# A change to a kernel

A Trainium2 kernel in Tile. Each change is traced through the code before it is run; then its result is given, and at the end why.

## The inputs

From the reference program:

~~~python
D_MODEL = 2048
BATCH = 1
SEQ = 256
DEPTH = 2
N_MIXERS = 2
CHUNK = 128
GMLP_EXPAND = 2
GMLP_WIDTH = GMLP_EXPAND * D_MODEL
GMLP_GROUPS = 16
GMLP_GROUP_DIM = GMLP_WIDTH // GMLP_GROUPS
SB_HEAD_DIM = 128
SB_HEADS = D_MODEL // SB_HEAD_DIM
SB_WIDTH = SB_HEADS * SB_HEAD_DIM
Q_BLOCK = 128
N_A = (DEPTH + 1) // 2
N_B = DEPTH // 2
EPS = 1e-6
kernel_name = "hybrid_gmlp_stickbreaking_trunk"
_drawn_inputs = setup_inputs
def setup_inputs(seed: int = 0) -> dict:
    key = jax.random.key(seed)
    ks = jax.random.split(key, 12)
    f32 = jnp.float32
    x = jax.random.normal(ks[0], (BATCH, SEQ, D_MODEL), f32)
    norm_g = 1.0 + 0.02 * jax.random.normal(ks[1], (DEPTH, D_MODEL), f32)
    a_w_in = jax.random.normal(ks[2], (N_A, D_MODEL, 3 * GMLP_WIDTH), f32) * D_MODEL ** -0.5
    a_v_norm_g = 1.0 + 0.02 * jax.random.normal(ks[3], (N_A, GMLP_WIDTH), f32)
    a_w_s = jax.random.normal(ks[4], (N_A, GMLP_GROUPS, CHUNK, CHUNK), f32) * (0.5 * CHUNK ** -0.5)
    a_b_s = 1.0 + 0.1 * jax.random.normal(ks[5], (N_A, GMLP_GROUPS, CHUNK), f32)
    a_w_out = jax.random.normal(ks[6], (N_A, GMLP_WIDTH, D_MODEL), f32) * GMLP_WIDTH ** -0.5
    b_w_in = jax.random.normal(ks[7], (N_B, D_MODEL, 4 * SB_WIDTH), f32) * D_MODEL ** -0.5
    b_w_out = jax.random.normal(ks[8], (N_B, SB_WIDTH, D_MODEL), f32) * SB_WIDTH ** -0.5
    final_g = 1.0 + 0.02 * jax.random.normal(ks[9], (D_MODEL,), f32)
    return {"x": x, "norm_g": norm_g, "a_w_in": a_w_in, "a_v_norm_g": a_v_norm_g,
            "a_w_s": a_w_s, "a_b_s": a_b_s, "a_w_out": a_w_out,
            "b_w_in": b_w_in, "b_w_out": b_w_out, "final_g": final_g}
def setup_inputs(seed=0):
    import zlib
    import numpy as np
    out = dict(_drawn_inputs(seed))
    spreads = {}
    factors = {'norm_g': 3.383, 'a_v_norm_g': 8.0, 'final_g': 2.786}
    for name, (base, spread) in spreads.items():
        noise = np.random.default_rng([zlib.crc32(name.encode()), seed]).standard_normal(out[name].shape)
        drawn = base * np.exp(spread * noise) if base else spread * noise
        out[name] = __import__('jax').numpy.asarray(drawn.astype(out[name].dtype))
    for name, factor in factors.items():
        out[name] = (out[name] * factor).astype(out[name].dtype)
    return out
~~~

## The kernel

This version passes the check below. Parts that the changes do not touch are left out, as marked.

~~~python
from contextlib import ExitStack
import concourse.bass as bass
import concourse.tile as tile
from concourse import mybir
from concourse.masks import make_identity
from concourse._compat import with_exitstack
F32 = mybir.dt.float32
F32R = mybir.dt.float32r
BF16 = mybir.dt.bfloat16
AF = mybir.ActivationFunctionType
ALU = mybir.AluOpType
P = 128
EPS = 1e-6
NEVER = -1e30
# ... lines 15 to 24 stand in the diff
                 a_w_out, b_w_in, b_w_out, final_g, out):
    nc = tc.nc
    PSUM = bass.MemoryType.PSUM
    NT, D = x.shape[1], x.shape[2]
    S = NT * P
    W = a_w_out.shape[0]
    G = wst.shape[1]
    GD = W // G
    H = D // P
    KD = D // P
    NC = D // CB
    NV = W // CB
    TPB = CB // P
    GPB = CB // GD
    QS = float(P) ** -0.5
    const = ctx.enter_context(tc.tile_pool(name="const", bufs=1))
    big = ctx.enter_context(tc.tile_pool(name="big", bufs=1))
    wraw = ctx.enter_context(tc.tile_pool(name="wraw", bufs=3))
    wspl = ctx.enter_context(tc.tile_pool(name="wspl", bufs=5))
    sraw = ctx.enter_context(tc.tile_pool(name="sraw", bufs=1))
    jk = ctx.enter_context(tc.tile_pool(name="jk", bufs=2))
    ps_acc = ctx.enter_context(tc.tile_pool(name="ps_acc", bufs=5, space=PSUM))
    ps_ms = ctx.enter_context(tc.tile_pool(name="ps_ms", bufs=3, space=PSUM))
    ident = const.tile([P, P], F32, name="ident")
    make_identity(nc, ident)
    half = const.tile([P, NT], F32, name="half")
    nc.vector.memset(half, -0.5)
    tbl = const.tile([P, NT], F32, name="tbl")
    nc.scalar.activation(tbl, half, AF.Gelu_apprx_tanh)
    warm = jk.tile([P, CB], BF16, tag="junk", bufs=1, name="warm")
# ... lines 55 to 58 left out
    NG = 2 * KD
    cols = const.tile([P, NG + G], F32, name="cols")
    nc.scalar.dma_start(cols, gcols)
    ssq = const.tile([P, NT, 3, NV], F32, name="ssq")
    def f(ap):
        return ap.bitcast(F32)
    def rstd(idx, nparts, n, name):
        tot = const.tile([P, NT], F32, name=f"{name}_tot")
        nc.vector.tensor_reduce(tot, ssq[:, :, idx, 0:nparts], axis=mybir.AxisListType.X, op=ALU.add)
        ms = const.tile([P, NT], F32, name=f"{name}_ms")
        nc.vector.tensor_scalar(ms, tot, 1.0 / n, EPS, op0=ALU.mult, op1=ALU.add)
        r = const.tile([P, NT], F32, name=f"{name}_r")
        nc.gpsimd.tensor_tensor(r, ms, half, op=ALU.pow)
        return r
    def squares(h, c, layer, n):
        for t in range(NT):
            junk = jk.tile([P, CB], BF16, tag="junk", bufs=1, name=f"junk{layer}_{c}_{t}")
            nc.scalar.activation(junk[:, 0:n], h[:, t, c * CB:c * CB + n], AF.Square,
                                 accum_out=ssq[:, t, layer, c:c + 1])
    low = [None]
    def cut(raw, n, name, by=2):
        hi = wspl.tile([P, 2, CB], F32R, tag="hi", name=f"{name}_hi")
        lo = wspl.tile([P, 2, CB], F32R, tag="lo", name=f"{name}_lo")
        for i in range(0, n, by):
            sl = slice(i, min(i + by, n))
            nc.scalar.copy(hi[:, sl], raw[:, sl])
            low[0] = nc.vector.tensor_sub(lo[:, sl], raw[:, sl], f(hi[:, sl]))
# ... lines 86 to 90 left out
    class Left:
        def __init__(self, hi, lo):
            self.hi, self.lo, self.s, self.ks = hi, lo, [], 0
        def part(self, k, t):
            sl = slice(t * P, (t + 1) * P)
            return self.hi[:, k, sl], self.lo[:, k, sl]
        def sums(self, ks, out, name):
            for k0 in range(0, ks, 4):
                n = min(4, ks - k0)
                full = []
                for i in range(2):
                    sl = slice(i * ks + k0, i * ks + k0 + n)
                    fl = sraw.tile([P, 4, S], F32, tag=f"b1{i + 1}_1", name=f"{name}_full{i}{k0}")
                    nc.vector.tensor_add(fl[:, 0:n], f(self.hi[:, sl, :]), f(self.lo[:, sl, :]))
                    full.append(fl)
                a11, a12 = full[0][:, 0:n, 0:P], full[1][:, 0:n, 0:P]
                a21, a22 = full[0][:, 0:n, P:S], full[1][:, 0:n, P:S]
                sm = [sraw.tile([P, 2, 4, P], F32, tag=f"b2{i + 1}_1", name=f"{name}_sm{i}{k0}") for i in range(2)]
                s1, s2, s3, s4 = sm[0][:, 0, 0:n], sm[0][:, 1, 0:n], sm[1][:, 0, 0:n], sm[1][:, 1, 0:n]
                nc.vector.tensor_sub(s1, a21, a22)
                nc.vector.tensor_sub(s3, a21, a11)
                nc.vector.tensor_sub(s2, a11, s1)
                nc.vector.tensor_sub(s4, a12, s2)
                for i, si in enumerate((s1, s2, s3, s4)):
                    o = out[:, :, i, k0:k0 + n]
                    nc.scalar.copy(o[:, 0], si)
                    nc.vector.tensor_sub(o[:, 1], si, f(o[:, 0]))
            self.s, self.ks = [out], ks
        def fifth(self, out, name):
            full = jk.tile([P, 2, S], F32, tag="sg0", bufs=1, name=f"{name}_full")
            sm = jk.tile([P, 4, P], F32, tag="sg1", bufs=1, name=f"{name}_sm")
            for i in range(2):
                for t in range(NT):
                    hi, lo = self.part(HALVES[i][4], t)
                    nc.vector.tensor_add(full[:, i, t * P:(t + 1) * P], f(hi), f(lo))
            a11, a12, a21, a22 = full[:, 0, 0:P], full[:, 1, 0:P], full[:, 0, P:S], full[:, 1, P:S]
            nc.vector.tensor_sub(sm[:, 0], a21, a22)
            nc.vector.tensor_sub(sm[:, 1], a11, sm[:, 0])
            nc.vector.tensor_sub(sm[:, 2], a21, a11)
            nc.vector.tensor_sub(sm[:, 3], a12, sm[:, 1])
            nc.scalar.copy(out[:, 0, :, 0], sm)
            nc.vector.tensor_sub(out[:, 1, :, 0], sm, f(out[:, 0, :, 0]))
            self.s.append(out)
        def sums_of(self, y, ks, out, name):
            a11, a12 = y[0][:, :, 0:P], y[1][:, :, 0:P]
            a21, a22 = y[0][:, :, P:S], y[1][:, :, P:S]
            s13, s24 = (jk.tile([P, ks, P], F32, tag=f"sg{i}", bufs=1, name=f"{name}_{i}") for i in range(2))
            def split(i, si):
                o = out[:, :, i, 0:ks]
                nc.scalar.copy(o[:, 0], si)
                nc.vector.tensor_sub(o[:, 1], si, f(o[:, 0]))
            nc.vector.tensor_sub(s13, a21, a22)
            nc.vector.tensor_sub(s24, a11, s13)
            split(0, s13)
            split(1, s24)
            nc.vector.tensor_sub(s13, a21, a11)
            nc.vector.tensor_sub(s24, a12, s24)
            split(2, s13)
            split(3, s24)
            self.s, self.ks = [out], ks
        def sum_part(self, i, k):
            o = self.s[k // 4]
            return o[:, 0, i, k % 4, :], o[:, 1, i, k % 4, :]
    queue, wait = [], [0]
    def tick(n):
        wait[0] -= n
        if wait[0] <= 0 and queue:
            wait[0], work = queue.pop(0)
            work()
    def drain():
        while queue:
            queue.pop(0)[1]()
    NOSYNC = mybir.DependencyInfo(mybir.DependencyClass.NoSync, mybir.DependencyReason.DATA)
# ... lines 164 to 177 stand in the diff
            self.groups = [(k, min(2, ks - k)) for k in range(0, ks, 2)]
        def bank(self, nm):
            return ps_acc.tile([P, CB], F32, tag="acc", name=f"{self.name}_{nm}")
        def load(self, i, j):
            tiles = []
# ... lines 183 to 191 stand in the diff
            for g, (k, n) in list(enumerate(self.groups))[2:]:
                raw = wraw.tile([P, 2, CB], F32, tag="raw", name=f"{self.name}_b1{j}_{g}")
                load(raw[:, 0:n], self.src(HALVES[1][k], n, j))
                tiles.append(raw[:, 0:n])
        def block(self, b, part, acc, nm, first=False):
            for g, (k0, n) in enumerate(self.groups):
                hi, lo = cut(b[g], n, f"{self.name}_{nm}{g}")
                for kk in range(n):
                    k = k0 + kk
                    lh, ll = part(k)
                    terms(acc, lh, ll, hi[:, kk, :], lo[:, kk, :], first and k == 0, k == self.ks - 1)
                tick(1)
                yield
        def minus(self, into, b0, b1):
            for g in range(len(self.groups)):
                nc.vector.tensor_sub(into[g], b0[g], b1[g])
        def plus(self, into, i, j, g0=0):
            for g, (k, n) in list(enumerate(self.groups))[g0:]:
                adds.append(nc.gpsimd.dma_start(into[g], self.src(HALVES[i][k], n, j), accum_op=ALU.add))
        def head(self):
            left = self.left
            self.b11 = self.load(0, 0)
            late = chain and self.name == "v2"
            if not late:
                self.b12 = self.load(0, 1)
            self.a = self.bank("a")
            for g, _ in enumerate(self.block(self.b11, lambda k: left.part(HALVES[0][k], 0), self.a, "p1", True)):
                yield
                if late and g == 0:
                    self.b12 = self.load(0, 1)
            self.b22 = self.load(1, 1)
            self.minus(self.b11, self.b12, self.b11)
            self.plus(self.b12, 1, 1)
            self.e = self.bank("e")
            yield from self.block(self.b11, lambda k: left.sum_part(0, k), self.e, "p5", True)
            self.b21 = self.load(1, 0)
            for g in range(len(self.b22)):
                nc.vector.tensor_add(self.b11[g], self.b22[g], self.b11[g])
            self.plus(self.b11, 1, 1, len(self.b22))
        def body(self, between=lambda: None):
            left = self.left
            b11, b12, b22, b21 = self.b11, self.b12, self.b22, self.b21
            def block(*args):
                for _ in self.block(*args):
                    between()
            a, e = self.a, self.e
            b = self.bank("b")
            nc.scalar.copy(b, a)
            es = jk.tile([P, CB], F32, tag="es", bufs=1, name=f"{self.name}_es")
            nc.scalar.copy(es, e)
            block(b11, lambda k: left.sum_part(1, k), b, "p6")
            c = self.bank("c")
            nc.scalar.copy(c, b)
            self.others(b21, 0)
            block(b21, lambda k: left.part(HALVES[1][k], 0), a, "p2")
            self.last_dve = nc.vector.tensor_add(b, b, es)
            self.others(b22, 1)
            block(b12, lambda k: left.sum_part(2, k), c, "p7")
            d = self.bank("d")
            self.last_act = nc.scalar.copy(d, c)
            self.minus(b11, b21, b11)
            block(b22, lambda k: left.sum_part(3, k), b, "p3")
            block(b11, lambda k: left.part(HALVES[1][k], 1), d, "p4")
            nc.vector.tensor_add(c, c, es)
            self.banks = ((a, d), (b, c))
            if self.mid is not None:
                self.mid(self)
            for _ in self.column(0):
                pass
        def column(self, j):
            left, banks = self.left, self.banks[j]
            for i in range(0, len(self.rest), 2):
                ks = self.rest[i:i + 2]
                raw = wraw.tile([P, 2, CB], F32, tag="raw", name=f"{self.name}_{j}{ks[0]}_raw")
# ... lines 266 to 280 left out
    adds, pending, prior, ex = [], [], [], None
    def run(pair):
        tail = pending.pop() if pending else iter(())
        steps = (3 if len(pair.groups) > 2 else 2) * len(pair.groups)
        n, i = prior.pop() if prior else 0, 0
        def between():
            nonlocal i
            for _ in range((i + 1) * n // steps - i * n // steps if i < steps else 0):
                next(tail, None)
            i += 1
            if i == steps:
                flush(tail)
        for _ in pair.head():
            between()
        pair.body(between)
        pending.append(pair.column(1))
        prior.append(len(pair.rest) // 2)
    def flush(tail=None):
        for _ in tail if tail is not None else (pending.pop() if pending else ()):
            pass
    def product(src, left, ks, name, evac, before=None):
        banks = [ps_acc.tile([P, CB], F32, tag="acc", name=f"{name}_acc{t}") for t in range(NT)]
        for k0 in ks[::2]:
            if before is not None:
                before(k0)
            raw = wraw.tile([P, 2, CB], F32, tag="raw", name=f"{name}_{k0}_raw")
# ... lines 307 to 317 left out
    def columns(w, c0, c1):
        w3 = w.rearrange("(k p) n -> p k n", p=P)
        def src(k0, n, j):
            n0 = (c0, c1)[j]
            return w3[:, k0:k0 + n, n0:n0 + CB]
        return src
# ... lines 324 to 326 left out
    def transposed(pt, get):
        for j in range(2):
            for t in range(NT):
                nc.tensor.transpose(pt[:, j, t * P:(t + 1) * P], get(j, t), ident)
    def home(tag, shape, dtype, name):
        return big.tile(shape, dtype, tag=tag, name=name)
    x_hi = home("x_hi", [P, KD, S], F32R, "x0_hi")
    x_lo = home("x_lo", [P, KD, S], F32R, "x0_lo")
    left = Left(x_hi, x_lo)
    vs_ = [home(f"v{i}", [P, NT, W // 2], F32, f"v{i}") for i in range(2)]
    def v_of(t, c0, n):
        i, c = divmod(c0, W // 2)
        return vs_[i][:, t, c:c + n]
    XC = 4
    raws = ("b11_0", "b12_0", "b22_0", "b21_0")
    w4 = a_w_in.rearrange("(k p) (c n) -> p k c n", p=P, n=CB)
    xr = []
    def load_x(i):
        xr.append(sraw.tile([P, XC, S], F32, tag=raws[i], name=f"xr{i}"))
        if i > 0:
            load(xr[i], xt[:, i * XC:(i + 1) * XC, :])
    hc = []
    def load_h(c):
        hc.append(sraw.tile([P, NT, CB], F32, tag=("b11_1", "b12_1", "b21_1", "b22_1")[c], name=f"h0_{c}"))
        load(hc[c], x[:, :, c * CB:(c + 1) * CB])
    def square(i):
        c, t = divmod(i, NT)
        junk = jk.tile([P, CB], BF16, tag="junk", bufs=1, name=f"junk0_{c}_{t}")
        nc.scalar.activation(junk, hc[c][:, t, :], AF.Square, accum_out=ssq[:, t, 0, c:c + 1])
    def split_x(k):
        g = cols[:, k:k + 1]
        xk = xr[k // XC][:, k % XC, :]
        nc.scalar.activation(x_hi[:, k, :], xk, AF.Identity, scale=g)
        nc.vector.scalar_tensor_tensor(x_lo[:, k, :], xk, g, f(x_hi[:, k, :]), op0=ALU.mult, op1=ALU.subtract)
    def evac_v(b, t, bank):
        vs = v_of(t, b * CB, CB)
        nc.scalar.activation(vs, bank, AF.Gelu_apprx_tanh, scale=r1[:, t:t + 1])
        junk = jk.tile([P, CB], BF16, tag="junk", bufs=1, name=f"junkv{b}_{t}")
        nc.scalar.activation(junk, vs, AF.Square, accum_out=ssq[:, t, 1, b:b + 1])
    banks = [[ps_acc.tile([P, CB], F32, tag="acc", name=f"v0_acc{t}{j}") for t in range(NT)] for j in range(2)]
    beyond = {2: lambda: load_x(1), 3: lambda: load_x(2), 4: lambda: load_h(0), 5: lambda: load_x(3),
              6: lambda: load_h(1), 7: lambda: load_h(2)}
    for k in range(KD // 2):
        raw = wraw.tile([P, 2, CB], F32, tag="raw", name=f"v0_{k}_raw")
        if k == 0:
            load_x(0)
            load(xr[0][:, 0:1, :], xt[:, 0:1, :])
            for j in range(2):
                load(raw[:, j], w4[:, k, NV + j, :])
        else:
            if k < XC:
                load(xr[0][:, k:k + 1, :], xt[:, k:k + 1, :])
            load(raw, w4[:, k, NV:NV + 2, :])
        if k in beyond:
            beyond[k]()
        split_x(k)
        hi, lo = cut(raw, 2, f"v0_{k}", by=1 if k == 0 else 2)
        if k >= 6:
            square(k - 6)
        for j in range(2):
            for t in range(NT):
                lh, ll = left.part(k, t)
# ... lines 389 to 396 stand in the diff
    for i in range(KD // 4):
        for k in range(2):
            split_x(KD // 2 + 2 * i + k)
        if i == KD // 4 - 1:
            r1 = rstd(0, NC, D, "n0")
        next(col)
        if i == 0:
            load_h(3)
# ... lines 405 to 411 stand in the diff
        run(v_pair0(b))
        chain.clear()
    yc = {}
    def make_yT(k2, tile_):
        yc[k2] = tile_
        pt = ps_ms.tile([P, 2, S], F32, tag="ms", name=f"yT{k2}")
        transposed(pt, lambda j, t: v_of(t, (k2 * 2 + j) * P, P))
        nc.scalar.copy(tile_[:, 0], pt)
        nc.vector.tensor_sub(tile_[:, 1], pt, f(tile_[:, 0]))
    def make_yTs(k2, tag, name):
        all_ = home(tag, [P, 4, 2, 2, S], F32R, name)
# ... lines 423 to 442 stand in the diff
            with tc.issue_after(ins_of(pair.last_act)), tc.issue_after(ins_of(pair.last_dve)):
                nc.gpsimd.affine_select(ws, ws, pattern=[[0, GPB], [1, P]], compare_op=ALU.is_ge, fill=0.0,
# ... lines 445 to 451 stand in the diff
                vs = v_of(t, b * CB, CB)
                nc.scalar.activation(vh, vs, AF.Identity, scale=rv[:, t:t + 1])
                nc.vector.scalar_tensor_tensor(vl, vs, rv[:, t:t + 1], f(vh), op0=ALU.mult, op1=ALU.subtract)
                mp = ps_ms.tile([P, CB], F32, tag="ms", name=f"mix{b}_{t}")
                for j in range(GPB):
                    o = mp[:, j * GD:(j + 1) * GD]
                    sl = slice(j * GD, (j + 1) * GD)
# ... lines 459 to 495 stand in the diff
    class YLeft(Left):
        def part(self, k, t):
# ... lines 498 to 515 stand in the diff
        hb[c] = po.tile([P, NT, CB], F32, tag="h", bufs=3, name=f"h{c}")
        nc.sync.dma_start(hb[c], x[:, :, c * CB:(c + 1) * CB])
    def add_h(c, t, bank):
        nc.vector.tensor_add(hb[c][:, t, :], bank, hb[c][:, t, :])
    def done_h(c):
        for t in range(NT):
            junk = jk.tile([P, CB], BF16, tag="junk", bufs=1, name=f"junk2_{c}_{t}")
            nc.scalar.activation(junk, hb[c][:, t, :], AF.Square, accum_out=ssq[:, t, 2, c:c + 1])
        nc.scalar.dma_start(hs[:, :, c * CB:(c + 1) * CB], hb[c])
        for k2 in range(c * TPB // 2, (c + 1) * TPB // 2):
            queue.append((2, lambda k2=k2: make_hT(k2)))
    def make_hT(k2):
        i = k2 // (KD // 4)
        if i not in x1:
            x1[i] = home(f"v{i}", [P, 2, KD // 2, S], F32R, f"x1_{i}")
        pt = ps_ms.tile([P, 2, S], F32, tag="ms", name=f"hT{k2}")
        c, e = divmod(k2, TPB // 2)
        transposed(pt, lambda j, t: hb[c][:, t, (e * 2 + j) * P:(e * 2 + j + 1) * P])
        for j in range(2):
            k = k2 * 2 + j
            g = cols[:, KD + k:KD + k + 1]
            o = x1[i][:, :, k % (KD // 2), :]
            nc.scalar.activation(o[:, 0, :], pt[:, j, :], AF.Identity, scale=g)
            nc.vector.scalar_tensor_tensor(o[:, 1, :], pt[:, j, :], g, f(o[:, 0, :]),
                                           op0=ALU.mult, op1=ALU.subtract)
    def beside_o0(k0):
        if k0 == rest[0]:
            load_hb(0)
            load_hb(1)
        if k0 == rest[12]:
            yl0.ready()
        next(turns, None)
        next(turns, None)
    def turn_y():
        yield from make_yTs(4, "x_hi", "yc1")
        yield from make_yTs(8, "x_lo", "yc2")
        for k2 in (14, 15):
            make_yT(k2, po.tile([P, 2, 2, S], F32R, tag=f"yc3_{k2}", name=f"yc3_{k2}"))
            yield
    turns = turn_y()
    def evac_pair0(pair):
        for j in range(2):
            for t in range(NT):
# ... lines 559 to 565 stand in the diff
        add_h(2 + j, t, bank)
# ... lines 567 to 580 stand in the diff
    p = o_pair(0, None, evac_pair0)
    p.rest = []
    for _ in p.head():
        next(g)
    flush(g)
# ... lines 586 to 605 stand in the diff
        next(tail)
    flush(tail)
    l0.close()
    r2 = rstd(2, NC, D, "n1")
    r2q = const.tile([P, NT], F32, name="r2q")
    nc.vector.tensor_scalar_mul(r2q, r2, QS)
    yf = home("x_hi", [P, H, S], F32, "yf")
    ex = ctx.enter_context(tc.tile_pool(name="ex", bufs=1))
    l1 = ctx.enter_context(ExitStack())
    pd = l1.enter_context(tc.tile_pool(name="pd", bufs=1))
    scr = pd.tile([P, 2, P], F32, tag="az", name="scr")
    nu = pd.tile([P, P], F32R, name="nu")
    nc.gpsimd.memset(scr, -1.0)
    mones = pd.tile([P, P], F32R, name="mones")
    nc.vector.tensor_copy(mones, scr[:, 0, :])
    scr2 = pd.tile([P, P], F32, tag="sh", name="scr2")
    nc.gpsimd.affine_select(scr2, scr[:, 0, :], pattern=[[-1, P]], compare_op=ALU.is_ge, fill=0.0,
# ... lines 623 to 631 left out
    def evac_qk(hg, j, t, bank):
        nm, r = (("q", r2q), ("k", r2))[j]
        sb = parts[nm, t] = jk.tile([P, CB], F32, tag=f"sg{t}", bufs=1, name=f"{nm}{hg}_{t}")
        nc.scalar.activation(sb, bank, AF.Identity, scale=r[:, t:t + 1])
# ... lines 636 to 638 left out
        def turn(k2):
            if j == 0 and k2 == 0:
                parts["s"] = home("x_lo", [P, 6, TPB, P], F32R, f"qks{hg}")
            if k2 == 0:
                parts[nm, "full"] = pd.tile([P, TPB, P], F32, tag=f"{nm}f", name=f"{nm}f{hg}")
            sp, full = parts["s"], parts[nm, "full"]
            if j == 0:
                hi, lo = (sp[:, 2 * i:2 * i + 2].rearrange("p a e t -> p (a e t)")
                          .rearrange("p (e t) -> p e t", t=S) for i in range(2))
            else:
                hi, lo = sp[:, 4], sp[:, 5]
            parts[nm, "of", hg] = full, hi, lo
            pt = ps_ms.tile([P, 2, S], F32, tag="ms", name=f"{nm}Tp{hg}_{k2}")
            transposed(pt, lambda i, t: sbs[t][:, (k2 * 2 + i) * P:(k2 * 2 + i + 1) * P])
            sl = slice(k2 * 2, k2 * 2 + 2)
            n = S if j == 0 else P
            nc.scalar.copy(hi[:, sl, :], pt[:, :, 0:n])
            nc.vector.tensor_sub(lo[:, sl, :], pt[:, :, 0:n], f(hi[:, sl, :]))
            nc.scalar.copy(full[:, sl, :], pt[:, :, P:S])
        for k2 in range(TPB // 2):
            queue.append((1, lambda k2=k2: turn(k2)))
        if j == 1 and hg % 2 == 1:
            heads(hg)
    def evac_v1(hg, t, bank):
        if t == 0:
            vh = pd.tile([P, CB], F32R, tag="vh", bufs=2, name=f"bvh{hg}")
            vl = pd.tile([P, CB], F32R, tag="vl", bufs=2, name=f"bvl{hg}")
# ... lines 666 to 674 left out
    SA = 2 * S
    SB = 2 * P
    def attention(hg, pr):
# ... lines 678 to 703 left out
        nc.scalar.activation(az, az, AF.Ln, bias=1.0)
# ... lines 705 to 710 left out
        sl = pd.tile([P, SA + SB], F32R, tag="sl", name=f"sl{n}")
# ... lines 712 to 727 left out
        al = pd.tile([P, 2, S], F32R, tag="sl", name=f"al{n}")
# ... lines 729 to 745 left out
    def heads(hg):
# ... lines 747 to 751 left out
        for i in range(2 * 2 + 1):
            queue.append((4, lambda: next(it)))
        if hg == H // TPB - 1:
            queue.append((1, gates_next))
    def qk_pair(hg):
        return Pair(columns(b_w_in, hg * CB, D + hg * CB), left1, KD, f"qk{hg}", KS_B,
                    lambda j, t, bank: evac_qk(hg, j, t, bank))
    def v_pair(hg):
        return Pair(columns(b_w_in, 2 * D + hg * CB, 2 * D + (hg + 1) * CB), left1, KD, f"bv{hg}", KS_B,
                    lambda j, t, bank: evac_v1(hg + j, t, bank))
    l2 = ctx.enter_context(ExitStack())
    pe = y_hi = y_lo = None
    gates = {}
    def gates_next():
        nonlocal pe, y_hi, y_lo
        l1.close()
        pe = l2.enter_context(tc.tile_pool(name="pe", bufs=1))
        y_hi = home("x_lo", [P, H, S], F32R, "y_hi")
        y_lo = pe.tile([P, H, S], F32R, name="y_lo")
    def evac_g(hg, t, bank):
        sg = gates[t] = jk.tile([P, CB], F32, tag=f"sg{t}", bufs=1, name=f"bsg{hg}_{t}")
        nc.scalar.activation(sg, bank, AF.Silu, scale=r2[:, t:t + 1])
# ... lines 774 to 776 left out
        def turn(k2):
            pt = ps_ms.tile([P, 2, S], F32, tag="ms", name=f"gT{hg}_{k2}")
            transposed(pt, lambda j, t: sgs[t][:, (k2 * 2 + j) * P:(k2 * 2 + j + 1) * P])
            e0 = hg * TPB + k2 * 2
            sl = slice(e0, e0 + 2)
            nc.vector.tensor_mul(yf[:, sl, :], pt, yf[:, sl, :])
            nc.scalar.copy(y_hi[:, sl, :], yf[:, sl, :])
            nc.vector.tensor_sub(y_lo[:, sl, :], yf[:, sl, :], f(y_hi[:, sl, :]))
        for k2 in range(TPB // 2):
            queue.append((1, lambda k2=k2: turn(k2)))
    p.body()
    pending.append(p.column(1))
    prior.append(len(p.rest) // 2)
    run(v_pair(0))
    run(qk_pair(1))
    run(qk_pair(2))
    run(v_pair(2))
    run(qk_pair(3))
    yl = Left(None, None)
    def in_order(pair):
        chain.append(None)
    for hg in (0, 2):
        run(Pair(columns(b_w_in, 3 * D + hg * CB, 3 * D + (hg + 1) * CB), left1, KD, f"bg{hg}", KS_B,
                 lambda j, t, bank, hg=hg: evac_g(hg + j, t, bank), mid=in_order if hg == 2 else None))
    flush()
    h = gf = None
    sqf = const.tile([P, NT, NC], F32, name="sqf")
    def part_of(t, c):
        return h[:, t, c * CB:(c + 1) * CB]
    def finish(c, t, acc):
        nc.vector.tensor_add(part_of(t, c), acc, part_of(t, c))
# ... lines 808 to 819 stand in the diff
    def beside_f0(k0):
        nonlocal h, gf
        if k0 == 0:
            yl.hi, yl.lo = y_hi, y_lo
        elif k0 == 8:
            drain()
            h = home("v0", [P, NT, D], F32, "h2")
            load_h2(0)
            gf = pe.tile([P, D], F32, name="gf")
# ... lines 829 to 835 stand in the diff
        tot = const.tile([P, 1], F32, name=f"nf_tot{t}")
        nc.vector.tensor_reduce(tot, sqf[:, t, 0:NC - 1], axis=mybir.AxisListType.X, op=ALU.add)
        pre = const.tile([P, 1], F32, name=f"nf_pre{t}")
        nc.vector.tensor_scalar(pre, tot, 1.0 / D, EPS, op0=ALU.mult, op1=ALU.add)
        return pre
    def store(t, pre, acc):
        ms = const.tile([P, 1], F32, name=f"nf_ms{t}")
        nc.vector.tensor_scalar(ms, sqf[:, t, NC - 1:NC], 1.0 / D, pre, op0=ALU.mult, op1=ALU.add)
        r = const.tile([P, 1], F32, name=f"nf_r{t}")
        nc.gpsimd.tensor_tensor(r, ms, half[:, 0:1], op=ALU.pow)
        for c in range(NC):
            hb = part_of(t, c)
            if c in (1, 2):
                nc.scalar.activation(hb, hb, AF.Identity, scale=r)
            elif c < NC - 1:
                nc.vector.tensor_scalar_mul(hb, hb, r)
            else:
                nc.vector.scalar_tensor_tensor(hb, acc, r, gf[:, c * CB:], op0=ALU.mult, op1=ALU.mult)
# ... lines 854 to 881 stand in the diff
        for i, k in enumerate(p.rest):
            hi, lo = last[i // 2]
            lh, ll = yl.part(k, t)
            terms(acc, lh, ll, hi[:, i % 2, :], lo[:, i % 2, :], False, k == p.rest[-1])
        square_f(NC - 1, t, acc)
        store(t, pre[t], acc)
TCKW = {"schedule_with_timeline_sim": True}
_OUT = ((P, 2, 2048), "float32")
def kernel(x, norm_g, a_w_in, a_v_norm_g, a_w_s, a_b_s, a_w_out, b_w_in, b_w_out, final_g):
    import numpy as np
    import concourse.bacc as bacc
    from concourse.bass_utils import run_bass_kernel_spmd
    x, norm_g, a_w_s, a_b_s = (np.asarray(a) for a in (x, norm_g, a_w_s, a_b_s))
    d = x.shape[2]
    laid = {
        "x": x[0].reshape(2, P, d).transpose(1, 0, 2),
# ... lines 898 to 900 left out
        "a_w_in": a_w_in[0], "a_v_norm_g": a_v_norm_g, "a_w_out": a_w_out[0],
# ... lines 902 to 905 left out
    for name, a in laid.items():
        a = np.ascontiguousarray(a)
        arrays[f"in_{name}"] = a
        args.append(nc.dram_tensor(f"in_{name}", a.shape, mybir.dt.from_np(a.dtype), kind="ExternalInput").ap())
    args.append(nc.dram_tensor("out_0", _OUT[0], mybir.dt.from_np(np.dtype(_OUT[1])), kind="ExternalOutput").ap())
# ... lines 911 to 914 left out
~~~

## The check

Each version is built for the chip and then run in the instruction-level simulator with its race detector on. The run must end, and the outputs must be finite and agree with the reference within bounds. A version can fail by a data race, a semaphore race, a deadlock, NaN or inf, wrong values, a read of memory that it has not written, or a refusal by the build. The simulator fills memory that was never written with NaN and refuses most reads of bytes that still belong to an earlier tile. Tile gives a tile its slot at its first write; tiles of one tag take their slots in the order in which the code first writes them, while other ready work may be reordered; a deadlock over slots is found when the kernel is built. The race detector takes semaphore waits and drains, with what follows from them, as order. Queue order serves between TensorE's matmuls and transposes, except in the row-tile case below; on another engine it does not order a compute instruction's write after an earlier compute instruction's read, whatever the distance. It also counts as data races, when nothing orders them, two engines on one PSUM bank and 32-partition quadrant, reads included; two matmuls from different row tiles of one tiling mode into one bank and quadrant; and two Pool instructions in which different Q7 cores both read or both write the same 16 partitions, the cores being counted from each operand's start partition. A wait on an engine's compute instruction covers its earlier compute instructions. Most reads of SBUF or PSUM bytes last written under another tensor's name are refused, padding included.

## Change 1, to the kernel above

~~~diff
--- before.py
+++ after.py
@@ -15,10 +15,10 @@
 CB = 512
 WARM = 9
 KS_A = 4
-KS_GU = 4
+KS_GU = (4, 5, 4, 5, 4, 5, 4, 5)
 KS_B = 5
-KS_O = 4
-KS_F = 4
+KS_O = 5
+KS_F = 5
 HALVES = (0, 1, 2, 3, 8), (4, 5, 6, 7, 9)
 @with_exitstack
 def trunk_kernel(ctx: ExitStack, tc: tile.TileContext, x, xt, gcols, wst, a_w_in, a_v_norm_g,
@@ -164,14 +164,19 @@
     chain = [None]
     def ins_of(x):
         return x.ins if hasattr(x, "ins") else x
-    def load(out, in_):
+    before = [None]
+    def load(out, in_, behind=None):
         ins = ins_of(nc.sync.dma_start(out, in_))
+        if behind and not chain:
+            tc.add_manual_dep(ins, before[0], NOSYNC, reason="order of loads")
+        before[0] = ins.name
         if chain:
             if chain[0] is not None:
                 tc.add_manual_dep(ins, chain[0], NOSYNC, reason="order of loads")
             chain[0] = ins.name
     class Pair:
-        def __init__(self, src, left, nk, name, ks, evac, mid=None):
+        def __init__(self, src, left, nk, name, ks, evac, mid=None, fifth=None):
+            self.fifth = fifth or (lambda j, name: ex.tile([P, 1, CB], F32, tag=f"b1{j + 1}_2", name=name))
             self.src, self.left, self.name, self.ks = src, left, name, ks
             self.evac, self.mid = evac, mid
             self.rest = [k for k in range(nk) if k not in HALVES[0][:ks] + HALVES[1][:ks]]
@@ -183,9 +188,12 @@
             for g, (k, n) in enumerate(self.groups):
                 if i and g >= 2:
                     break
-                raw = (sraw if g < 2 else ex).tile([P, n, CB], F32, tag=f"b{i + 1}{j + 1}_{g}",
-                                                   name=f"{self.name}_b{i}{j}_{g}")
-                load(raw, self.src(HALVES[i][k], n, j))
+                name = f"{self.name}_b{i}{j}_{g}"
+                if g < 2:
+                    raw = sraw.tile([P, n, CB], F32, tag=f"b{i + 1}{j + 1}_{g}", name=name)
+                else:
+                    raw = self.fifth(j, name)
+                load(raw, self.src(HALVES[i][k], n, j), behind=tiles[-1:] if g >= 2 else None)
                 tiles.append(raw)
             return tiles
         def others(self, tiles, j):
@@ -389,8 +397,29 @@
                 terms(banks[j][t], lh, ll, hi[:, j, :], lo[:, j, :], k == 0, False)
     def v_pair0(b):
         p = Pair(columns(a_w_in, W + b * CB, W + (b + 1) * CB), left, KD, f"v{b}", KS_A,
-                 lambda j, t, bank: evac_v(b + j, t, bank))
+                 lambda j, t, bank: evac_v(b + j, t, bank), mid=lambda pair: mid_v(b, pair))
         return p
+    l0 = ctx.enter_context(ExitStack())
+    py = l0.enter_context(tc.tile_pool(name="py", bufs=1))
+    pv = ctx.enter_context(ExitStack())
+    vgs = pv.enter_context(tc.tile_pool(name="pv", bufs=2))
+    def gain(b, pair):
+        vg = vgs.tile([P, CB], F32, tag="vg", name=f"vg{b}")
+        with tc.issue_after(ins_of(adds[-1])):
+            nc.gpsimd.dma_start(vg, a_v_norm_g[0:1, b * CB:(b + 1) * CB].to_broadcast([P, CB]))
+        for t in range(NT):
+            queue.append((1, lambda t=t: times(v_of(t, b * CB, CB), vg)))
+    def times(vs, vg):
+        with tc.issue_after(ins_of(low[0])):
+            nc.vector.tensor_mul(vs, vs, vg)
+    def mid_v(b, pair):
+        for i in (b - 2, b - 1):
+            gain(i, pair)
+        if b == NV - 2:
+            queue.append((1, x_fifth))
+    def x_fifth():
+        with tc.issue_after(ins_of(low[0])):
+            left.fifth(jk.tile([P, 2, 4, 1, P], F32R, tag="more", bufs=1, name="xs0e"), "s0e")
     p0 = v_pair0(0)
     p0.banks, p0.rest = banks, list(range(KD // 2, KD))
     col = p0.column(0)
@@ -405,7 +434,7 @@
         if i < 3:
             square(2 + 2 * i)
             square(3 + 2 * i)
-    left.sums(max(KS_A, KS_GU), home("xs", [P, 2, 4, max(KS_A, KS_GU), P], F32R, "xs0"), "s0")
+    left.sums(KS_A, home("xs", [P, 2, 4, KS_A, P], F32R, "xs0"), "s0")
     pending.append(p0.column(1))
     prior.append(KD // 4)
     for b in range(2, NV, 2):
@@ -423,20 +452,15 @@
         for i in range(4):
             make_yT(k2 + i, all_[:, i])
             yield
-    l0 = ctx.enter_context(ExitStack())
-    py = l0.enter_context(tc.tile_pool(name="py", bufs=1))
     def yc3(k2):
         return py.tile([P, 2, 2, S], F32R, tag="yc3", bufs=2, name=f"yc3_{k2}")
     with ExitStack() as lg:
-        pa = lg.enter_context(tc.tile_pool(name="pa", bufs=1))
+        ex = lg.enter_context(tc.tile_pool(name="exg", bufs=1))
         pb = lg.enter_context(tc.tile_pool(name="pb", bufs=2))
-        mixed = {}
         rv = None
         def mixing(b, pair):
-            vg = pa.tile([P, CB], F32, tag="vg", name=f"vg{b}")
             ws = pb.tile([P, GPB, P], F32, tag="ws", name=f"ws{b}")
             with tc.issue_after(ins_of(adds[-1])):
-                nc.gpsimd.dma_start(vg, a_v_norm_g[0:1, b * CB:(b + 1) * CB].to_broadcast([P, CB]))
                 nc.gpsimd.dma_start(ws, wst[:, b * GPB:(b + 1) * GPB, :])
             wh = pb.tile([P, GPB, P], F32R, tag="wh", name=f"wh{b}")
             wl = pb.tile([P, GPB, P], F32R, tag="wl", name=f"wl{b}")
@@ -445,7 +469,6 @@
                                         base=0, channel_multiplier=-1)
                 nc.scalar.copy(wh, ws)
                 nc.vector.tensor_sub(wl, ws, f(wh))
-            mixed[b] = []
             for t in range(NT):
                 vh = pb.tile([P, CB], F32R, tag="vh", name=f"vh{b}_{t}")
                 vl = pb.tile([P, CB], F32R, tag="vl", name=f"vl{b}_{t}")
@@ -459,37 +482,32 @@
                     nc.tensor.matmul(o, wh[:, j, :], vh[:, sl], start=True, stop=False)
                     nc.tensor.matmul(o, wh[:, j, :], vl[:, sl], start=False, stop=False)
                     nc.tensor.matmul(o, wl[:, j, :], vh[:, sl], start=False, stop=True)
-                ym = pa.tile([P, CB], F32, tag=f"ym{t}", name=f"ym{b}_{t}")
-                nc.vector.tensor_mul(ym, mp, vg)
-                mixed[b].append(ym)
+                for j in range(GPB):
+                    g = NG + b * GPB + j
+                    sl = slice(j * GD, (j + 1) * GD)
+                    nc.scalar.activation(vs[:, sl], mp[:, sl], AF.Identity, bias=cols[:, g:g + 1])
         def evac_gu(b, j, t, bank):
-            ym = mixed[b][t]
-            if j == 0:
-                sg = jk.tile([P, CB], F32, tag=f"sg{t}", bufs=1, name=f"sg{b}_{t}")
-                nc.scalar.activation(sg, bank, AF.Silu, scale=r1[:, t:t + 1])
-                for i in range(GPB):
-                    g = b * GPB + i
-                    sl = slice(i * GD, (i + 1) * GD)
-                    nc.vector.scalar_tensor_tensor(ym[:, sl], ym[:, sl], cols[:, NG + g:NG + g + 1], sg[:, sl],
-                                                   op0=ALU.add, op1=ALU.mult)
-            else:
-                y = v_of(t, b * CB, CB)
-                nc.scalar.activation(y, bank, AF.Gelu_apprx_tanh, scale=r1[:, t:t + 1])
-                nc.vector.tensor_mul(y, y, ym)
+            y = v_of(t, b * CB, CB)
+            sg = jk.tile([P, CB], F32, tag=f"sg{t}", bufs=1, name=f"{'gu'[j]}{b}_{t}")
+            nc.scalar.activation(sg, bank, (AF.Silu, AF.Gelu_apprx_tanh)[j], scale=r1[:, t:t + 1])
+            nc.vector.tensor_mul(y, y, sg)
         def mid_gu(b, pair):
             nonlocal rv
             if rv is None:
                 rv = rstd(1, NV, W, "nv")
+                for i in (NV - 2, NV - 1):
+                    gain(i, pair)
             mixing(b, pair)
             if b == NV - 1:
                 flush(make_yTs(0, "xs", "yc0"))
                 for k2 in (12, 13):
                     make_yT(k2, yc3(k2))
         for b in range(NV):
-            run(Pair(columns(a_w_in, 2 * W + b * CB, b * CB), left, KD, f"gu{b}", KS_GU,
+            run(Pair(columns(a_w_in, 2 * W + b * CB, b * CB), left, KD, f"gu{b}", KS_GU[b],
                      lambda j, t, bank, b=b: evac_gu(b, j, t, bank), mid=lambda pair, b=b: mid_gu(b, pair)))
         flush()
         prior.clear()
+    pv.close()
     hs = ctx.enter_context(tc.tile_pool(name="hs", bufs=1, space=bass.MemoryType.DRAM)).tile([P, NT, D], F32, name="hs")
     po = l0.enter_context(tc.tile_pool(name="po", bufs=1))
     KY = W // P
@@ -498,18 +516,22 @@
             sl = slice(t * P, (t + 1) * P)
             return yc[k // 2][:, 0, k % 2, sl], yc[k // 2][:, 1, k % 2, sl]
         def ready(self):
-            full = [sraw.tile([P, KS_O, S], F32, tag=f"b21_{i}", name=f"so_full{i}") for i in range(2)]
+            full = [sraw.tile([P, 4, S], F32, tag=f"b21_{i}", name=f"so_full{i}") for i in range(2)]
             for i in range(2):
-                for k2 in range(KS_O // 2):
-                    y = yc[i * KS_O // 2 + k2]
+                for k2 in range(2):
+                    y = yc[2 * i + k2]
                     nc.vector.tensor_add(full[i][:, 2 * k2:2 * k2 + 2], f(y[:, 0]), f(y[:, 1]))
-            self.sums_of(full, KS_O, home("v1", [P, 2, 4, KS_O, P], F32R, "so"), "so_sm")
+            self.sums_of(full, 4, home("v1", [P, 2, 4, 4, P], F32R, "so"), "so_sm")
+        def ready5(self):
+            with tc.issue_after(ins_of(low[0])):
+                self.fifth(more("soe"), "soe")
     class HLeft(Left):
         def part(self, k, t):
             sl = slice(t * P, (t + 1) * P)
             i, k = divmod(k, KD // 2)
             return x1[i][:, 0, k, sl], x1[i][:, 1, k, sl]
-    more = jk.tile([P, 2, 4, 1, P], F32R, tag="more", bufs=1, name="xs1e")
+    def more(name):
+        return jk.tile([P, 2, 4, 1, P], F32R, tag="more", bufs=1, name=name)
     yl0, left1 = YLeft(None, None), HLeft(None, None)
     hb, x1 = {}, {}
     def load_hb(c):
@@ -559,7 +581,21 @@
                 add_h(j, t, pair.banks[j][t])
         done_h(0)
     def o_pair(c, evac, mid):
-        return Pair(columns(a_w_out, c * CB, (c + 1) * CB), yl0, KY, f"o{c}", KS_O, evac, mid=mid)
+        def fifth(j, name):
+            return jk.tile([P, 1, CB], F32, tag=f"sg{j}", bufs=1, name=name)
+        return Pair(columns(a_w_out, c * CB, (c + 1) * CB), yl0, KY, f"o{c}", KS_O if c else 4, evac, mid=mid, fifth=fifth)
+    def beside(p, g):
+        i = -1
+        def between():
+            nonlocal i
+            i += 1
+            if i < 9 and i % 3 < 2:
+                next(g)
+            if i == 8:
+                flush(g)
+        for _ in p.head():
+            between()
+        return between
     def plain(c, ks, before=None):
         return product(block_of(a_w_out, c * CB, CB), yl0, ks, f"op{c}", lambda t, bank: add_h(c, t, bank), before)
     def evac_o(j, t, bank):
@@ -567,14 +603,14 @@
         if t == NT - 1:
             done_h(2 + j)
             if j == 0:
-                queue.append((1, lambda: left1.fifth(more, "xs1e")))
+                queue.append((1, lambda: left1.fifth(more("xs1e"), "xs1e")))
     def mid_o2(pair):
         load_hb(3)
         queue.append((1, lambda: left1_sums()))
     def left1_sums():
         left1.hi, left1.lo = x1[0][:, 0], x1[0][:, 1]
         left1.sums(4, home("xs", [P, 2, 4, 4, P], F32R, "xs1"), "s1")
-    rest = list(range(2 * KS_O, KY))
+    rest = list(range(8, KY))
     g = plain(0, rest[16:20] + rest[:16] + rest[20:], beside_o0)
     for _ in range(8):
         next(g)
@@ -586,20 +622,19 @@
     p.body()
     load_hb(2)
     g = plain(1, rest)
-    for _ in range(8):
+    for i in range(6):
         next(g)
+        if i == 1:
+            yl0.ready5()
     p = o_pair(2, evac_o, mid_o2)
-    for _ in p.head():
-        next(g)
-    flush(g)
+    p.body(beside(p, g))
     done_h(1)
-    p.body()
     tail = p.column(1)
     while len(queue) > TPB // 2:
         queue.pop(0)[1]()
     p = Pair(columns(b_w_in, 0, D), left1, KD, "qk0", 4, lambda j, t, bank: evac_qk(0, j, t, bank),
              mid=lambda pair: drain())
-    for _ in range(8):
+    for _ in range(7):
         next(tail)
     drain()
     for _ in p.head():
@@ -808,12 +843,11 @@
         if c == 1:
             later.append((c, t))
         else:
-            finished(c, t)
+            square_f(c, t, part_of(t, c))
+            gain_f(c, t)
     later = []
-    def finished(c, t):
-        hb = part_of(t, c)
-        square_f(c, t, hb)
-        nc.vector.tensor_mul(hb, hb, gf[:, c * CB:(c + 1) * CB])
+    def gain_f(c, t):
+        nc.vector.tensor_mul(part_of(t, c), part_of(t, c), gf[:, c * CB:(c + 1) * CB])
     def square_f(c, t, hb):
         junk = pe.tile([P, CB], BF16, tag="junk", bufs=2, name=f"junkf{c}_{t}")
         nc.scalar.activation(junk, hb, AF.Square, accum_out=sqf[:, t, c:c + 1])
@@ -829,7 +863,8 @@
             with tc.issue_after(ins_of(low[0])):
                 nc.gpsimd.dma_start(gf, final_g.rearrange("(o d) -> o d", o=1).to_broadcast([P, D]))
         elif k0 == 10:
-            yl.sums_of((yf[:, 0:KS_F], yf[:, KS_F:2 * KS_F]), KS_F, home("xs", [P, 2, 4, KS_F, P], F32R, "ys"), "ys_sm")
+            yl.sums_of((yf[:, 0:4], yf[:, 4:8]), 4, home("xs", [P, 2, 4, 4, P], F32R, "ys"), "ys_sm")
+            yl.fifth(jk.tile([P, 2, 4, 1, P], F32R, tag="more", bufs=1, name="yse"), "yse")
     def load_h2(c):
         load(h[:, :, c * CB:(c + 1) * CB], hs[:, :, c * CB:(c + 1) * CB])
     def known(t):
@@ -854,28 +889,33 @@
             (nc.sync if c % 2 == 0 else nc.scalar).dma_start(out[:, t, c * CB:(c + 1) * CB], hb)
     def mid_f(pair):
         for c, t in later:
-            finished(c, t)
+            square_f(c, t, part_of(t, c))
         src = block_of(b_w_out, D - CB, CB)
         for k0, tag in zip(pair.rest[::2], ("b21_0", "b21_1", "b12_0", "b12_1")):
             raw = sraw.tile([P, 2, CB], F32, tag=tag, name=f"fl_{k0}_raw")
             nc.sync.dma_start(raw, src(k0, 2))
             last.append(raw)
-        for t in range(NT):
-            bank = pair.banks[1][t]
-            nc.vector.tensor_add(bank, bank, part_of(t, NC - 1))
+        residual(pair, 0)
+    def residual(pair, t):
+        bank = pair.banks[1][t]
+        nc.vector.tensor_add(bank, bank, part_of(t, NC - 1))
     last = []
     flush(product(block_of(b_w_out, 0, CB), yl, list(range(H)), "f0", lambda t, bank: finish(0, t, bank), beside_f0))
     f1 = product(block_of(b_w_out, CB, CB), yl, list(range(H)), "f1", lambda t, bank: finish(1, t, bank),
                  lambda k0: load_h2(1 + k0 // 4) if k0 in (0, 4, 8) else None)
     p = Pair(columns(b_w_out, 2 * CB, 3 * CB), yl, H, "f2", KS_F,
              lambda j, t, bank: finish(2, t, bank), mid=mid_f)
-    for _ in range(4):
+    for _ in range(2):
         next(f1)
     for _ in p.head():
         next(f1)
     flush(f1)
     p.body()
     last = [cut(raw, 2, f"fl_{i}") for i, raw in enumerate(last)]
+    with tc.issue_after(ins_of(low[0])):
+        residual(p, 1)
+        for c, t in later:
+            gain_f(c, t)
     pre = [known(t) for t in range(NT)]
     for t in range(NT):
         acc = p.banks[1][t]
~~~

### Trace

1. The hunks in order:
- Constants: KS_GU becomes a tuple of 4 and 5; KS_O and KS_F become 5.
- `load` gains `before`/`behind`, a NoSync edge between loads.
- `Pair` gains `fifth`; the third group's raw tile comes from it, with tags `b1{j}_2` or `sg{j}`.
- v phase: pools `py` and `pv` (tag `vg`, 2 slots) open earlier. `mid_v`, `gain`, `times` and `x_fifth` are added, with tag `more`.
- `left.sums` uses KS_A.
- gu phase: pool `exg`. `vg`/`ym` go from `pa`; the mix result lands in `v0`/`v1` with a bias, then two products.
- `ready` is fixed at 4, and `ready5` and `more(name)` are new.
- `o_pair`/`beside`: `rest` is 8 to 31; the order of op1, pair o2 and `done_h(1)` is altered; the qk0 lead is 7.
- Final phase: `square_f`/`gain_f` are split, `yl.fifth` is added, `residual` is per t, f1 lead is 2.

2. v gain. At b=2, `mid_v` calls gain(0) and gain(1). Has column 1 been evacuated by then? With KS_A=4 there are 2 groups and steps = 4. The head yields 2+2 = 4 times, so `flush(tail)` runs in the head, before mid. `evac_v` writes vs and squares it before `times` scales it, so ssq stays free of the gain. The work per pair is 4 items of weight 1; each block ticks twice, and seven blocks give 14 ticks. Both `vg` tiles are read before gain(2) at b=4 writes a slot. The last pair adds `x_fifth`, a fifth item; gu0 empties it before gu1 needs k=4. gains 6 and 7 come in gu0's mid, after gu0's head has flushed v7 and after `rstd`. This closes.

3. Mix algebra. Before: (mix(v·rv)·vg + b)·silu·gelu. After: mix(v·vg·rv) + b, then two multiplies. vg varies along the free axis and the mix runs over partitions, so the two commute. `nc.scalar.activation(vs[:, sl], mp[:, sl], AF.Identity, bias=cols[:, g:g + 1])` writes vs after vh and vl read it, under the same tile name, and mp for t uses only that t. ScalarE may read PSUM. Column 0 and column 1 evacuations come after mid. Closed.

4. Fifth parts. `sums` sets `s=[out]` and `fifth` appends, so sum_part(i, 4) takes s[1], index 0. `fifth` fills sm 0..3 as s1, s2, s3, s4, which matches the order in `sums`. HALVES names k=8 and 9. For x, KD covers them. For y, yc[4] comes from `make_yTs(4, ...)` through `turns`, before `ready5`. For yf, drain at k0=8 precedes k0=10. `more` has one slot: s0e is last read in gu7, soe in o2's p3, xs1e in bg2, and each next first write follows. `sg0`/`sg1` temporaries of 2 KiB fit their tags. Closed.

5. Space. `py` (2 slots of 4 KiB) now overlaps the v phase. In gu, `pa` (vg plus two ym, 6 KiB) leaves, while `pv` (4 KiB) and `exg` (4 KiB) come: a growth of 2 KiB. Left-out lines prevent a full total. The stacks close in order: lg, pv, then `po` opens on l0.

6. op1 beside o2. rest has 24 k, so 12 steps. 6 are taken first. The o2 head yields 3+3 = 6 times, giving i=0..5, and next is called at 0, 1, 3, 4. p6 gives i=6, 7 (next) and i=8 (flush). 6+6 = 12. Banks: op1 holds two, and a, e, b make five; c is first written after p6, where the flush has evacuated op1. No slot cycle. load_hb(3) in mid takes h0's slot; make_hT(0) and make_hT(1) were queued by done_h(0) earlier, and the ticks of op1's first steps pop them.

7. Now the removed place of done_h(1). Formerly the order was `flush(g)`, `done_h(1)`, `p.body()`. Now it is `p.body(beside(p, g))`, then `done_h(1)`. What depends on it? `done_h(1)` queues `make_hT(k2)` for k2 = 2 and 3, since TPB//2 = 2. `body` calls `self.mid(self)`, here `mid_o2`, which does `queue.append((1, lambda: left1_sums()))`. That append now happens inside body, before done_h(1).

8. Does left1_sums need hb[1]? `left1.hi, left1.lo = x1[0][:, 0], x1[0][:, 1]`, then `left1.sums(4, ...)`. In `sums`, ks=4 and k0=0, so sl is 0:4 for i=0 and 4:8 for i=1. x1[0] covers k 0..7, as `i = k2 // (KD // 4)` with KD//4 = 4. k = k2*2 + j, so k 4..7 are written only by make_hT(2) and make_hT(3).

9. Could another line produce them earlier? make_hT is queued only in `done_h`; evac_pair0 calls `done_h(0)`, evac_o calls `done_h(2 + j)`. hb[1] itself is complete after op1's flush in p6, but its transposes are not queued there. The queue pops from the front everywhere: `tick`, `drain` and `while len(queue) > TPB // 2: queue.pop(0)[1]()`. After mid the order is: left1_sums, then make_hT(4), make_hT(5) and the fifth from column 0, then make_hT(2), make_hT(3). Whether column 0 ticks (lines 266 to 280 are left out) changes only when, not which comes first.

10. What does the read meet? x1_0 is `home("v0", ...)`, first written by make_hT(0). Bytes of k 4..7 in the hi and lo halves have no writer under x1_0 earlier in code, so Tile has no producer to wait for. Those bytes were last written as v0 (tag shared). `nc.vector.tensor_add(fl[:, 0:n], f(self.hi[:, sl, :]), f(self.lo[:, sl, :]))` with sl 4:8 reads them. Such a read is refused by the check. The later make_hT(2) would merely wait for that reader.

11. Final phase, briefly. f2 has rest 10..15, 3 raws in `last`, indices i//2 = 0..2. f1 takes 2+6 = 8 steps for 16 k. `square_f` for column 1 precedes `gain_f`, and residual t=1 lands before the matmuls with start False, whose bits are set. These close.

12. The forecast: the certain fault is the sums of x1_0 on k 4..7 ahead of their transposes, on every schedule, since the code order itself puts the reader first. It would stop as a read of bytes under another tile's name, ahead of any comparison of values. Space is the remaining uncertainty.

Verdict before the run: it reads memory that it has not written, or goes out of bounds (chance of passing: 4 in 100).

### Result

The version read memory that it had not written, or went out of bounds.

~~~text
RuntimeError: Attempt to read data for sbuf tensor x1_0_5173 (id: 1018) accessed memory that's potentially conflicting with
  - v0_113 (line 340, id: 14)
~~~

## Trying a fix

Step 10 found it, on the queue order of step 9. In the message, `x1_0_5173` (id 1018) is the tile read by `left1_sums`; `v0_113` (line 340, id 14) is the earlier `v0` tile, whose bytes still fill k 4 to 7.

~~~diff
--- before.py
+++ after.py
@@ -607,4 +607,5 @@
     def mid_o2(pair):
         load_hb(3)
+        done_h(1)
         queue.append((1, lambda: left1_sums()))
     def left1_sums():
@@ -629,5 +630,4 @@
     p = o_pair(2, evac_o, mid_o2)
     p.body(beside(p, g))
-    done_h(1)
     tail = p.column(1)
     while len(queue) > TPB // 2:
~~~

op1 is flushed at i=8, in p6, so `hb[1]` is complete before `mid_o2`. The queue then holds `make_hT(2)` and `make_hT(3)` ahead of `left1_sums`, and the `fifth` still follows `make_hT(4)`. All are drained before qk0's head. No tile or byte is added. The h slots keep their order. What remains is a second fault later in the kernel, a race or wrong values, that the stopped run could not reach. Chance of passing: 84 in 100.

The patched version passed the check.

The run confirms that k 4 to 7 have their writers before `left1_sums`; nothing was run on a chip. The patch cures the fault: `make_hT(2)` and `make_hT(3)` are queued first, and no extra order is added. It keeps every part of the change, but leaves those transposes no tick in p2, p7, p3 or p4, since `mid_o2` runs after all of these blocks. Calling `done_h(1)` after `flush(g)` in `between` would queue them in time for those ticks.

## Why change 1 failed

The deciding rule is the check's refusal of bytes last written under another tensor's name, together with the code's own order: every pop takes the front of the queue. The unchanged kernel called `done_h(1)` before `p.body()`, so both transposes were queued before `mid_o2` appended their reader. On a chip (not run) the code settles it: the sums would use stale v0 values.

The trace in hindsight. Steps 7 to 10 decided it, and they hold. Recounts hold: 12 op1 steps as 6 + 6, o2's three groups, k 4..7 from k2 = 2 and 3, f2's three raws, 8 f1 steps. Step 6's evacuation of op1 rests on `product` lines left out, and step 9 says the same of `column`. Step 5 left space open; the failing version was built and ran, which settles it. The patched version, differing only in where `done_h(1)` is called, passed the check, which bears out the gain, fifth and final-phase steps. The trace named no second fault, and none showed.

To carry over. When a call that queues producers moves past a body whose mid hook queues their reader, list the FIFO's append order and match each slice the reader takes to the queued item that writes it.
